# Gated three-branch attention encoder layer with a squared-ReLU feed-forward

A Trainium2 kernel in Tile, and a series of changes to it. Each change is traced through the code, then its result is given.

The kernel normalizes 512 tokens of width 1024, runs one memory attention and two biased self-attentions, gates and merges their projections, and adds a squared-ReLU feed-forward before a final norm. Most matmul operands are split into a high and a low `F32R` part, and `mm3` forms three matmul products in PSUM; some gate weight blocks use a seven-product scheme whose input forms `halves_of` prepares in `pieces`. Work is queued as `unit` entries that run in list order, with weight chunks fetched ahead, while `tick()` runs the delayed calls in `wlows`, `lows` and `soon`, mostly splits, and `flush` runs those in `later`, mostly PSUM readers. Tiles share slots by tag: `s4` has 21, `h2` 20, `blk` 8 and `raw` 2, and a slot returns when the last accessor of its tile is done. `InOrder` keeps the vector, scalar and tensor engines' instructions in program order, and the semaphores come from the tracked reads and writes of each tile.

## The inputs

The reference program's inputs, by name, type and shape:

~~~text
x_prompt: float32 [1, 256, 1024]
x_sample: float32 [1, 256, 1024]
mem_prompt: float32 [1, 256, 1024]
mem_sample: float32 [1, 256, 1024]
rel_bias: float32 [32, 20]
norm1_g: float32 [1, 1024]
w_in: float32 [1, 1024, 6656]
mem_norm_g: float32 [1, 1024]
w_mem_kv: float32 [1, 1024, 1024]
sink_logit: float32 [1, 8]
w_branch_a: float32 [1, 512, 1024]
w_branch_b: float32 [1, 256, 1024]
w_branch_m: float32 [1, 512, 1024]
w_out: float32 [1, 1024, 1024]
norm2_g: float32 [1, 1024]
w_up: float32 [1, 1024, 4096]
w_down: float32 [1, 4096, 1024]
final_norm_g: float32 [1024]
~~~

## The kernel

This version passes the check below. Parts that the changes do not touch are left out, as marked.

~~~python
import math
from contextlib import ExitStack
import numpy as np
import concourse.bass as bass
import concourse.tile as tile
from concourse import mybir
from concourse._compat import with_exitstack
F32 = mybir.dt.float32
F32R = mybir.dt.float32r
AF = mybir.ActivationFunctionType
ALU = mybir.AluOpType
AX = mybir.AxisListType
P = 128
D = 1024
KD = D // P
T = 512
NT = T // P
S = 256
EPS = 1e-6
NEG = -1e30
DIL = 4
NH_A, NH_B = 8, 4
NPH = 2 * DIL - 1
PH = 128
HD, HD_M = 64, 128
def _t5_bucket(rel):
    half = 16
    ret = (rel > 0).astype(np.int32) * half
    n = np.abs(rel)
    max_exact = half // 2
    large = max_exact + (np.log(np.maximum(n, 1) / max_exact) / np.log(1024 / max_exact)
                         * (half - max_exact)).astype(np.int32)
    large = np.minimum(large, half - 1)
    return (ret + np.where(n < max_exact, n, large)).astype(np.int32)
# ... lines 35 to 50 left out
    def __init__(self, tc, engine):
        self.tc, self.engine = tc, engine
    def __getattr__(self, name):
        method = getattr(self.engine, name)
        def call(*args, **kw):
            return self.tc.keep_in_program_order(method(*args, **kw))
        return call
@with_exitstack
def encoder_kernel(ctx: ExitStack, tc: tile.TileContext, a: dict, out: bass.AP):
    nc = tc.nc
    V, A, E = (InOrder(tc, e) for e in (nc.vector, nc.scalar, nc.tensor))
    G, SP = nc.gpsimd, nc.sync
    sb = ctx.enter_context(tc.tile_pool(name="sb", bufs=1))
    ps = ctx.enter_context(tc.tile_pool(name="ps", bufs=8, space=bass.MemoryType.PSUM))
    dr = ctx.enter_context(tc.tile_pool(name="dr", bufs=1, space=bass.MemoryType.DRAM))
    stages = ExitStack()
    at = [stages.enter_context(tc.tile_pool(name="at", bufs=1))]
    ctx.callback(stages.close)
    cnt = [0]
    def nm(s):
        cnt[0] += 1
        return f"{s}{cnt[0]}"
    def s4(s="s"):
        return sb.tile([P, 2, T], F32R, tag="s4", name=nm(s), bufs=21)
    def h2(s="h", dt=F32):
        return sb.tile([P, T], dt, tag="h2", name=nm(s), bufs=20)
    def bank(s="ps"):
        return ps.tile([P, 512], F32, tag="ps", name=nm(s))
    def const(s, shape, dt=F32):
        return sb.tile(shape, dt, name=s, tag=s, bufs=1)
    def small(s, n, bufs=6):
        return sb.tile([P, n], F32, tag=s, name=nm(s), bufs=bufs)
    def f(x):
        return x.bitcast(F32)
    def wide(s):
        return at[0].tile([P, 512], F32, tag="bias", name=nm(s), bufs=3, padded_shape=[P, 768])
    PHS = ((0, 4), (4, NPH))
# ... lines 88 to 97 left out
    def load_consts():
        SP.dma_start(ident, a["ident"])
        SP.dma_start(tab[0:32], a["rel_bias"])
        SP.dma_start(tab[32:36], a["neg"])
        SP.dma_start(sink, bass.AP(tensor=a["sink"].tensor, offset=a["sink"].offset, ap=[[0, P], [1, NH_A]]))
        for (f0, f1), o in zip(PHS, oh):
            SP.dma_start(o[0:36, :(f1 - f0) * PH], a["onehot"][:, f0 * PH:f1 * PH])
# ... lines 105 to 108 left out
    def unit(fn, *srcs):
        units.append((fn, srcs))
    def raw_tile():
        return sb.tile([P, 1024], F32, tag="raw", name=nm("raw"), bufs=2)
    def w_tile():
        return sb.tile([P, 1024], F32R, tag="w", name=nm("w"), bufs=10)
    sub = [V]
    def halves(raw, hi, lo, c):
        A.activation(hi[:, c], raw[:, c], AF.Copy)
        sub[0].tensor_tensor(lo[:, c], raw[:, c], f(hi[:, c]), op=ALU.subtract)
    def chunk(src, n=1024):
        raw, hi, lo = raw_tile(), w_tile(), w_tile()
        SP.dma_start(raw[:, :n], src)
        halves(raw, hi, lo, slice(0, n))
        return hi, lo
# ... lines 124 to 126 left out
    soon = []
    def tick():
        for todo in (wlows, lows, soon):
            now = todo[:]
            todo.clear()
            for fn in now:
                fn()
    def run():
# ... lines 135 to 137 left out
        for i, (fn, srcs) in enumerate(units):
            done += len(srcs)
            for fetch in (True, False):
# ... lines 141 to 146 left out
                if fetch:
                    fn(*got[i])
    def mm3(o, wh, wl, xh, xl, first, last, more=False):
        E.matmul(o, wh, xh, start=first, stop=False, skip_group_check=more)
        E.matmul(o, wh, xl, start=False, stop=False, skip_group_check=more)
        E.matmul(o, wl, xh, start=False, stop=last, skip_group_check=more)
    def fm(w, X, o):
        n = len(X)
        for k in range(n):
            c = slice(k * P, (k + 1) * P)
            mm3(o, w[0][:, c], w[1][:, c], X[k][:, 0], X[k][:, 1], k == 0, k == n - 1)
    def tm(X, srcs, n, after):
# ... lines 159 to 172 left out
        return [(lambda w, ts=range(NT), i=i: step(w, i, ts), (src, kk * n)) for i, src in enumerate(srcs)]
    def two(src, hi, lo, scale=None):
        A.activation(hi, src, AF.Copy, scale=1.0 if scale is None else scale)
        if scale is None:
            V.tensor_tensor(lo, src, f(hi), op=ALU.subtract)
        else:
            V.scalar_tensor_tensor(lo, src, scale, f(hi), op0=ALU.mult, op1=ALU.subtract)
    def square(accs, r, k, keep=False):
        q = h2("sq") if keep else r
        A.activation(q, r, AF.Square)
        if k < 2:
            accs.append(q)
        else:
            (G, V)[k % 2].tensor_tensor(accs[k % 2], accs[k % 2], q, op=ALU.add)
# ... lines 187 to 200 left out
    def rows_of(dg):
        p = bank()
        E.matmul(p, ones, dg, start=True, stop=True)
        rf = h2("rf")
        A.activation(rf, p, AF.Copy)
        return rf
    XM, RM, RX, X = [], [], [], []
    MK, MV, mr, pk, xs = [], [], [], [], []
    later = []
    def mem_load(*ks):
        for k in ks:
            r = h2("mr")
            SP.dma_start(r, a["memT"][:, k])
            RM.append(r)
    def mem_split(*ks):
        for k in ks:
            x = s4("m")
            A.activation(x[:, 0], RM[k], AF.Copy, scale=gains[:, 1, k:k + 1])
            V.scalar_tensor_tensor(x[:, 1], RM[k], gains[:, 1, k:k + 1], f(x[:, 0]), op0=ALU.mult,
                                   op1=ALU.subtract)
            XM.append(x)
    def mem_k(w, i, j):
# ... lines 223 to 231 left out
        for h in range(4):
            c = slice(j * 512 + h * P, j * 512 + (h + 1) * P)
            mm3(pk[h], w[0][:, c], w[1][:, c], x[:, 0], x[:, 1], k == 0, k == KD - 1)
    def x_load(*ks):
        for k in ks:
            r = h2("xr")
            SP.dma_start(r, a["xT"][:, k])
            RX.append(r)
    def mem_start():
        msq = []
        ws = [(raw_tile() if i < 2 else sb.tile([P, 1024], F32, tag="s4", name=nm("raw"), bufs=21),
# ... lines 243 to 245 left out
        def w_load(i, cs=(both,)):
            for c in cs:
                (SP if i else A).dma_start(ws[i][0][:, c], a["w_mem"][i][:, c])
# ... lines 249 to 280 left out
    def mem_last(w, rp, dg):
        mem_k(w[1:], 3, 1)
        mr.extend((rp, rows_of(dg)))
# ... lines 284 to 286 left out
    def mem_keys():
        for h in range(4):
            m = h2("mk")
            V.tensor_tensor(m, pk[h], mr[1], op=ALU.mult)
            MK.append(m)
    def mem_keys_split():
        for h in range(4):
            x = s4("mk")
            two(MK[h], x[:, 0], x[:, 1])
            MK[h] = x
    unit(mem_keys)
    def mem_v(t, p):
        m = s4("mv")
        two(p, m[:, 0], m[:, 1], mr[0][:, t:t + 1])
        MV.append(m)
    vu = tm(XM, [a["w_mem"][4 + i] for i in range(4)], 512, lambda t, p: later.append(lambda: mem_v(t, p)))
    def x_rows():
        xs.append(rows_of(xs[2][1]))
    def x_split(*ks):
        for k in ks:
            if k < KD:
# ... lines 308 to 314 left out
    def x_squares():
        for k in range(KD):
            square(xs, RX[k], k, True)
    unit(x_squares)
    unit(*vu[0])
    scr = dr.tile([20, NPH, PH], F32, name="scr")
    def tables():
        for (f0, f1), o in zip(PHS, oh):
            w = (f1 - f0) * PH
            p = bank()
            E.matmul(p[0:20, :w], tab, o[0:36, :w], start=True, stop=True)
            ts = wide("tb")
            V.tensor_copy(ts[0:20, :w], p[0:20, :w])
            tbs.append(ts)
    tbs = []
    def spread():
        for (f0, f1), ts in zip(PHS, tbs):
            for ph in range(f0, f1):
                n = 20 if ph == NPH // 2 else 12
                c = slice((ph - f0) * PH, (ph - f0 + 1) * PH)
                G.dma_start(scr[0:n, ph], ts[0:n, c])
# ... lines 336 to 348 left out
    def bias_rows(dst, h, hstep, nh, ph, nph):
        src = bass.AP(tensor=scr.tensor, offset=scr.offset + (h * NPH + ph) * PH,
                      ap=[[1, 64], [hstep * NPH * PH, nh], [PH, nph], [1, 64]])
        SP.dma_start(dst.rearrange("p h (r j) -> p h r j", j=64), src)
    def sm_tile():
        return at[0].tile([P, 2, 384], F32, tag="sp", name=nm("sp"), bufs=3)
    def bias_tile():
        return at[0].tile([P, 2, 384], F32, tag="bias", name=nm("bias"), bufs=3)
# ... lines 357 to 366 left out
    def exps(s, src, w, st, scale=1.0):
        for i in range(2):
            A.activation(s[:, i, :w], src(i), AF.Exp, bias=st[:, i:i + 1], scale=scale,
                         accum_out=st[:, 2 + i:3 + i])
    def norm(s, w, st):
        V.reciprocal(st[:, 6:8], st[:, 2:4])
        G.tensor_tensor(s[:, :, :w], s[:, :, :w], st[:, 6:8].unsqueeze(2).to_broadcast([P, 2, w]), op=ALU.mult)
    def turn(s, k0, n):
        b = bank("tp")
        for k in range(n):
            for i in range(2):
                E.transpose(b[:, (2 * k + i) * P:(2 * k + i + 1) * P], s[:, i, (k0 + k) * P:(k0 + k + 1) * P],
                            ident)
        return b
    OM, OA, OB = [None] * 4, [None] * 4, [None] * 2
    q_m, q_a, k_a, VA, VB, V12, QB = {}, {}, {}, [], [], {}, {}
    HALF = (slice(0, 64), slice(64, 128))
# ... lines 384 to 397 left out
        def s1():
            r["t"] = turn_two(r["s"])
# ... lines 400 to 409 left out
    def by64(x):
        return x.rearrange("p (r j) -> p r j", j=64)
    def turned(x):
        x = by64(x)
        return bass.AP(tensor=x.tensor, offset=x.offset + 63, ap=[*x.ap[:-1], [-1, 64]])
    def split_q(p, scale):
        QQ = s4("qq")
# ... lines 417 to 423 left out
    def split_k(p):
        KK, KL = s4("kk"), s4("kl")
# ... lines 426 to 432 left out
    def scores(o, QQ, KKL, e, b, i):
        c = slice(b * S + i * P, b * S + (i + 1) * P)
        k = slice(b * S, (b + 1) * S)
        for n, K in enumerate(KKL):
            E.matmul(o, QQ[:, e, c], K[:, e, k], start=(n == 0), stop=(n == 1))
    def turn_two(s):
        t = at[0].tile([P, 2, 512], F32R, tag="pT", name=nm("pT"), bufs=2)
        two(turn(s, 0, 2), t[:, 0], t[:, 1])
        return t
    def values(o, v, t, k, last):
        for n in range(2):
            E.matmul(o, v[k], t[:, n, k * S:(k + 1) * S], start=(k == n == 0), stop=last and n == 1)
    def head_out(o, r, O, e, b):
        if b == 0:
            r["sum"] = h2("sum")
        x = h2("lo")
        A.activation(x[HALF[0], :S], o[HALF[1], :S], AF.Copy)
        V.tensor_tensor(turned(r["sum"][HALF[e], b * S:(b + 1) * S]), by64(o[HALF[0], :S]), by64(x[HALF[0], :S]),
                        op=ALU.add)
        if b:
            h = r["sum"][HALF[e]]
            G.tensor_copy(O[HALF[e], 0], h)
            G.tensor_tensor(O[HALF[e], 1], h, f(O[HALF[e], 0]), op=ALU.subtract)
    def att_a(j, e):
        both = {}
        h = j + 4 * e
        def one(b):
            r = {}
            def s0():
                if b == 0:
                    both["bias"] = biases.pop(0)
                p = bank("sc").rearrange("p (i k) -> p i k", i=2)
                s, st = sm_tile(), small("st", 8)
                for i in range(2):
                    scores(p[:, i], q_a[j], k_a[0], e, b, i)
                for i in range(2):
                    V.tensor_tensor_reduce(s[:, i, :S], p[:, i], both["bias"][:, i, :S], scale=1.0,
                                           scalar=sink[:, h:h + 1], op0=ALU.add, op1=ALU.max,
                                           accum_out=st[:, 4 + i:5 + i])
                V.tensor_scalar(st[:, 0:2], st[:, 4:6], -1.0, None, op0=ALU.mult)
                exps(s, lambda i: s[:, i, :S], S, st)
                A.activation(st[:, 4:6], st[:, 0:2], AF.Exp, bias=sink[:, h:h + 1])
                V.tensor_tensor(st[:, 2:4], st[:, 2:4], st[:, 4:6], op=ALU.add)
                r["s"], r["norm"] = s, lambda: norm(s, S, st)
            def s1():
                r["t"] = turn_two(r["s"])
            def s2():
                o = bank("o")
                for k in range(2):
                    values(o[:, :S], [VA[2 * b + i][:, e] for i in range(2)], r["t"], k, k == 1)
                if OA[j] is None:
                    OA[j] = s4("oa")
                head_out(o, both, OA[j], e, b)
            return s0, lambda: r["norm"](), s1, s2
        return [one(b) for b in range(2)]
    def att_b(j, e):
# ... lines 489 to 491 left out
        def one(b):
            r = {}
            def s0():
# ... lines 495 to 497 left out
                for i in range(2):
                    p = bank("sc")
                    scores(p[:, :S], QB[j, 0, 0], QB[j, 0, 1], e, b, i)
                    for rl in range(2):
# ... lines 502 to 505 left out
                    V.tensor_tensor_reduce(s[:, i], p[:, :384], both["bias"][:, i], scale=1.0, scalar=NEG,
                                           op0=ALU.add, op1=ALU.max, accum_out=st[:, 4 + i:5 + i])
                V.tensor_scalar(st[:, 0:2], st[:, 4:6], -1.0, None, op0=ALU.mult)
                exps(s, lambda i: s[:, i], 384, st)
                r["s"], r["norm"] = s, lambda: norm(s, 384, st)
            def s1():
                r["t"] = turn_two(r["s"])
                r["t2"] = h2("pT")
                V.tensor_copy(r["t2"][:, :S], turn(r["s"], 2, 1)[:, :S])
            def s2():
                o = bank("o")
                v = [VB[2 * b + k][:, h] for k in range(2)]
                values(o[:, :S], v, r["t"], 0, False)
# ... lines 519 to 522 left out
                values(o[:, :S], v, r["t"], 1, True)
                if OB[j] is None:
                    OB[j] = s4("ob")
                head_out(o, both, OB[j], e, b)
            return s0, lambda: r["norm"](), s1, s2
        return [one(b) for b in range(2)]
    def flush(n=2):
        for fn in later[:n]:
            fn()
        del later[:n]
    def proj(src, use):
        def go(w):
            p = bank()
            fm(w, X, p)
            later.append(lambda: use(p))
        return go, (src,)
    QS = HD ** -0.5
    def put(d, k, scale=1.0, query=False):
        def use(p):
            d[k] = h2("q")
            A.activation(by64(d[k]), turned(p) if query else by64(p), AF.Copy, scale=scale)
        return use
    def put_split(d, k, how, *args):
        return lambda p: d.__setitem__(k, how(p, *args))
    def split_m(p):
        x = s4("qm")
        two(p, x[:, 0], x[:, 1])
        return x
# ... lines 551 to 559 left out
    GM = {}
    P_gm = [proj(a["w_g"][ff, 2], put(GM, ff)) for ff in range(KD)]
    def put_v1(t, p):
        if t % 2 == 0:
            va = h2("va", F32R)
            VA.extend(va.rearrange("p (t e n) -> p t e n", t=2, e=2)[:, i] for i in range(2))
        vb = h2("vb", F32R).rearrange("p (h n) -> p h n", h=4)
        VB.append(vb)
        for v, src, n in ((VA[t], p[:, :P], 2), (vb, p[:, P:384], 4)):
            two(src.rearrange("p (h n) -> p h n", h=n), v[:, :, :64], v[:, :, 64:])
    def put_v12(t, p):
        b, i = divmod(t, 2)
        for rl in range(2):
            v = at[0].tile([P, S], F32, tag="v12", name=nm("v12"), bufs=8)
            A.activation(v[HALF[0]], p[HALF[rl], :S], AF.Copy)
            V.tensor_copy(v[HALF[1]], p[HALF[rl], S:])
            V12[b, 2 * i + rl] = v
    def delayed(put):
        return lambda t, p: later.append(lambda: put(t, p))
    P_v1 = tm(X, [a["w_v1"][i] for i in range(4)], 384, delayed(put_v1))
    P_v2 = tm(X, [a["w_v2"][i] for i in range(4)], 512, delayed(put_v12))
    def late_pool():
        stages.close()
        at[0] = stages.enter_context(tc.tile_pool(name="ml", bufs=1))
    def block_tile():
        return at[0].tile([P, 1024], F32, tag="blk", name=nm("blk"), bufs=8)
    SEVEN = ("P1", "P2", "Q5", "Q3", "Q6", "P7", "Q4")
    ONTO = dict(P1="12", Q5="22", Q6="21")
    BANK = dict(P1="a", P2="a", Q5="d", Q3="d", Q6="c", P7="e", Q4="e")
    def halves_of(X, forms):
        u, l = slice(0, S), slice(S, 2 * S)
        kept = {}
        def pair():
            return h2("d").rearrange("p (j t) -> p j t", j=2)
        def parted(d, hi, lo):
            def upper():
                A.activation(hi, d, AF.Copy)
                lows.append(lambda: V.tensor_tensor(lo, d, f(hi), op=ALU.subtract))
            soon.append(upper)
        def put(S, j, d):
            hi, lo = (x[:, 512 * j:512 * j + 512].rearrange("p (j t) -> p j t", j=2) for x in forms[S])
            parted(d, hi, lo)
        def less(x, y, out):
            e = pair()
            V.tensor_tensor(e, f(x), f(y), op=ALU.subtract)
            V.tensor_tensor(out, e[:, 0], e[:, 1], op=ALU.add)
        def minus(x, d, out):
            V.tensor_tensor(out, f(x[:, 0]), d, op=ALU.subtract)
            V.tensor_tensor(out, out, f(x[:, 1]), op=ALU.add)
        def s1(j):
            d = kept[1, j] = pair()
            for i in range(2):
                k = 2 * j + i
                less(X[k][:, :, l], X[k + 4][:, :, l], d[:, i])
            put("Q5", j, d)
        def s2(j):
            d = kept[2, j] = pair()
            for i in range(2):
                minus(X[2 * j + i][:, :, u], kept[1, j][:, i], d[:, i])
            put("Q6", j, d)
        def s4_(j):
            d = pair()
            for i in range(2):
                minus(X[2 * j + i + 4][:, :, u], kept[2, j][:, i], d[:, i])
            put("Q3", j, d)
        def s3(j):
            for i in range(2):
                x, d = X[2 * j + i], pair()[:, 0]
                less(x[:, :, u], x[:, :, l], d)
                parted(d, x[:, 0, l], x[:, 1, l])
        return [lambda fn=fn, j=j: fn(j) for fn in (s1, s2, s4_, s3) for j in range(2)]
    def form_of(X, forms, n, k):
        if n in forms:
            return [x[:, k * S:(k + 1) * S] for x in forms[n]]
        kk, c = {"P1": (0, 0), "P2": (4, 0), "P7": (0, S), "Q4": (4, S)}[n]
        return [X[k + kk][:, i, c:c + S] for i in range(2)]
    def seven(X, forms, block, tiles, put, room=lambda n: h2("e")):
        t, banks, e = {}, {}, {}
        def by2(x):
            return x.rearrange("p (f n) -> p f n", f=2)
        def load():
            t["T"], t["C"] = tiles()
            SP.dma_start(by2(t["T"]), block("11"))
            SP.dma_start(by2(t["C"]), block("12"))
            G.dma_start(by2(t["C"]), block("22"), accum_op=ALU.add)
        def weights(n):
            hi, lo = w_tile(), w_tile()
            if n in ("P2", "Q3"):
                src = raw_tile()
                SP.dma_start(by2(src), block("21" if n == "P2" else "22"))
            else:
                src = t["C" if n == "P7" else "T"]
            A.activation(hi, src, AF.Copy)
            def low():
                V.tensor_tensor(lo, src, f(hi), op=ALU.subtract)
                if n in ONTO:
                    G.dma_start(by2(src), block(ONTO[n]), accum_op=ALU.add)
            wlows.append(low)
            return hi, lo
        def go(n, w):
            tick()
            new = n in ("P1", "Q5", "Q6", "P7")
            if new:
                banks[BANK[n]] = bank()
            b = banks[BANK[n]]
            for j in range(2):
                for k in range(4):
                    c = slice(j * 512 + k * P, j * 512 + (k + 1) * P)
                    xh, xl = form_of(X, forms, n, k)
                    mm3(b[:, j * S:(j + 1) * S], w[0][:, c], w[1][:, c], xh, xl, new and j == k == 0, k == 3, j > 0 or not new)
            flush(9)
            later.append(lambda: take(n, b))
        def take(n, b):
            def copy(name):
                e[name] = room(name)
                A.activation(e[name], b, AF.Copy)
            if n == "P1":
                copy("p")
            elif n == "P2":
                put("11", b)
            elif n == "Q5":
# ... lines 681 to 683 left out
            elif n == "Q6":
                v = e["21"] = room("21")
                V.tensor_tensor(v, b, e["p"], op=ALU.subtract)
                for m in ("12", "22"):
                    V.tensor_tensor(e[m], e[m], v, op=ALU.add)
                soon.append(lambda: put("12", e["12"]))
            elif n == "P7":
                V.tensor_tensor(e["22"], e["22"], b, op=ALU.subtract)
                soon.append(lambda: put("22", e["22"]))
            else:
                V.tensor_tensor(e["21"], b, e["21"], op=ALU.subtract)
                soon.append(lambda: put("21", e["21"]))
        return load, [(lambda w, n=n: go(n, w), (lambda n=n: weights(n),)) for n in SEVEN]
    XF = {}
    pieces = halves_of(X, XF)
    def early(i):
        if i == 0:
            XF["Q5"] = [sb.tile([P, 1024], F32R, tag="s4", name=nm("f"), bufs=21) for _ in range(2)]
        pieces[i]()
    att = ([att_m(h, b) for h in range(4) for b in range(2)]
           + [u for j in range(4) for e in range(2) for u in att_a(j, e)]
           + [u for j in range(2) for e in range(2) for u in att_b(j, e)])
    fill = (P_m[1:2] + [P_ka] + P_m[2:3] + P_a[0:1] + P_m[3:4] + P_v1
            + P_a[1:2] + P_v2 + P_a[2:3] + P_b[0:3] + P_a[3:4] + P_b[3:9]
            + P_b[9:12] + P_gm)
    wanted = [(j + 4 * e, 0) for j in range(4) for e in range(2)] + [(h, 1) for h in range(4)]
    unit(lambda: flush(9))
    unit(mem_keys_split)
    unit(lambda: ahead.__setitem__(0, 3))
    unit(lambda: sub.__setitem__(0, G))
    unit(*P_m[0])
    unit(flush)
    unit(*fill.pop(0))
    for n in range(len(att) + 3):
        if n % 2 == 0 and n >= 4 and wanted:
            unit(lambda hd=wanted.pop(0): fetch_bias(*hd))
        for stage, lag in ((3, 3), (1, 1), (2, 2), (0, 0)):
            if 0 <= n - lag < len(att):
                unit(att[n - lag][stage])
        unit(flush)
        if fill:
            unit(*fill.pop(0))
    unit(lambda: flush(9))
    unit(lambda: sub.__setitem__(0, V))
    while fill:
        unit(*fill.pop(0))
        unit(flush)
    MG, wb, sg = [], [], {}
    def start_late():
        late_pool()
        for n in ("Q6", "Q3"):
            XF[n] = [at[0].tile([P, 1024], F32R, tag="blk", name=nm("f"), bufs=8) for _ in range(2)]
    def gates(q, br):
        def block(n):
            k, f0 = int(n[0]) - 1, 4 * q + 2 * (int(n[1]) - 1)
            return a["w_g"][f0:f0 + 2, br, :, k * 512:(k + 1) * 512].rearrange("f p c -> p f c")
        def tiles():
            return block_tile(), block_tile()
        both = {}
        def room(n):
            if n == "p":
                return h2("e")
            if n[1] not in both:
                x = both[n[1]] = sb.tile([P, 2, T], F32, tag="s4", name=nm("g"), bufs=21)
                for j in range(2):
                    sg[4 * q + 2 * (int(n[1]) - 1) + j, br] = x[:, :, j * S:(j + 1) * S]
            return both[n[1]][:, int(n[0]) - 1]
        def put(n, x):
            A.activation(room(n), x, AF.Sigmoid)
        return seven(X, XF, block, tiles, put, room)
    def gate(w, ff, br):
        tick()
        p = bank()
        fm(w, X, p)
        g = h2("g")
        A.activation(g, p, AF.Sigmoid)
        sg[ff, br] = g.rearrange("p (i t) -> p i t", i=2)
    def memory_branch(w):
        tick()
        ff = len(MG)
        A.activation(GM[ff], GM[ff], AF.Sigmoid)
        p = bank()
        fm(w, OM, p)
        MG.append(GM[ff])
        flush(9)
        later.append(lambda: V.tensor_tensor(GM[ff], p, GM[ff], op=ALU.mult))
    def branches(ff, w, *more):
        tick()
        if more:
            wb[:] = more
        c0 = (ff % 4) * 256
        for br, (wh, wl, O) in enumerate(((*w, OA), (*(x[:, c0:c0 + 256] for x in wb[0]), OB))):
            p = bank()
            fm((wh, wl), O, p)
            flush(9)
            later.append(lambda br=br, p=p: gated(ff, br, p))
    def gated(ff, br, p):
        x, p, g = sg[ff, br], *(y.rearrange("p (i t) -> p i t", i=2) for y in (p, MG[ff]))
        V.tensor_tensor(x, p, x, op=ALU.mult)
        V.tensor_tensor(g, g, x, op=ALU.add)
    M = []
    def merge(*ks):
        for k in ks:
            x = s4("mg")
            A.activation(x[:, 0], MG[k], AF.Copy)
            V.tensor_tensor(x[:, 1], MG[k], f(x[:, 0]), op=ALU.subtract)
            M.append(x)
    def half_chunk(src):
        raw, hi, lo = raw_tile(), w_tile(), w_tile()
        SP.dma_start(raw[:, :512], src)
        A.activation(hi[:, :512], raw[:, :512], AF.Copy)
        wlows.append(lambda: V.tensor_tensor(lo[:, :512], raw[:, :512], f(hi[:, :512]), op=ALU.subtract))
        return hi[:, :512], lo[:, :512]
    unit(start_late)
    def branch_unit(ff):
        unit(lambda *w: branches(ff, *w), (lambda: half_chunk(a["w_bam"][ff][:, :512]),),
             *([(a["w_bb"][ff // 4],)] if ff % 4 == 0 else []))
    g4 = [gates(1, br) for br in range(2)]
    for ff in range(KD):
        unit(memory_branch, (lambda ff=ff: half_chunk(a["w_bam"][ff][:, 512:]),))
    for q in range(2):
        if q == 0:
            for ff in range(4):
                for br in range(2):
                    unit(lambda w, ff=ff, br=br: gate(w, ff, br), (a["w_g"][ff, br],))
                    unit(lambda i=2 * ff + br: early(i) if i < 6 else None)
                branch_unit(ff)
                if ff == 2:
                    for br in range(2):
                        unit(g4[br][0])
        for n in range(7 if q else 0):
            for br in range(2):
                unit(*g4[br][1][n])
                if n == 1:
                    unit(pieces[6 + br])
        for ff in range(4, 8) if q else ():
            branch_unit(ff)
            if ff == 4:
                unit(lambda: merge(*range(4)))
            if ff > 5:
                unit(lambda ff=ff: merge(ff - 2))
    unit(lambda: (flush(9), merge(6, 7)))
    X1, H = [], []
    def out_proj(*ws):
        tick()
        n = len(ws)
        ps_ = [bank() for _ in ws]
        for ks in (range(KD),) if n == 1 else (range(KD // 2), range(KD // 2, KD)):
            for w, p in zip(ws, ps_):
                for k in ks:
                    c = slice(k * P, (k + 1) * P)
                    mm3(p, w[0][:, c], w[1][:, c], M[k][:, 0], M[k][:, 1], k == 0, k == KD - 1)
        for p in ps_:
            ff = len(H)
            r = h2("xr")
            A.dma_start(r, a["xT"][:, ff])
            V.tensor_tensor(r, p, r, op=ALU.add)
            X1.append(r)
            x = s4("h")
            A.activation(x[:, 0], r, AF.Copy, scale=gains[:, 2, ff:ff + 1])
            V.scalar_tensor_tensor(x[:, 1], r, gains[:, 2, ff:ff + 1], f(x[:, 0]), op0=ALU.mult,
                                   op1=ALU.subtract)
            H.append(x)
    unit(out_proj, *[(a["w_o"][ff],) for ff in range(3)])
    for ff in range(3, KD):
        unit(out_proj, (a["w_o"][ff],))
    NC = 8
    ss = const("ss", [P, NT, 2])
    rr = const("rr", [P, NT, 2])
    fs = const("fs", [P, NT, 3])
    fr = const("fr", [P, NT])
    x1d = dr.tile([NT, P, D], F32, name="x1d")
    def turn_x1(t, hh):
        b = bank("tp")
        for i in range(4):
            E.transpose(b[:, i * P:(i + 1) * P], X1[4 * hh + i][:, t * P:(t + 1) * P], ident)
        x = h2("xt")
        A.activation(x, b, AF.Copy)
        A.activation(h2("junk"), b, AF.Square, accum_out=ss[:, t, hh:hh + 1])
        A.dma_start(x1d[t, :, hh * 512:(hh + 1) * 512], x)
    def inv_ms():
        r, n = rr[:, :, 0], rr[:, :, 1]
        V.tensor_tensor(r, ss[:, :, 0], ss[:, :, 1], op=ALU.add)
        V.tensor_scalar(r, r, 1.0 / D, EPS, op0=ALU.mult, op1=ALU.add)
        V.reciprocal(r, r)
        V.tensor_scalar(n, r, -1.0, None, op0=ALU.mult)
    UP, blocks = {}, {}
    up_bank = {}
    def up(w, ff, half):
        tick()
        if half == 0:
            up_bank[ff] = w, bank()
        w, p = up_bank[ff]
        for k in range(4 * half, 4 * half + 4):
            c = slice(k * P, (k + 1) * P)
            mm3(p, w[0][:, c], w[1][:, c], H[k][:, 0], H[k][:, 1], k == 0, k == KD - 1)
        flush(9)
        if half:
            later.append(lambda: put_up(ff, p))
    def put_up(ff, p):
        c, m = divmod(ff, 4)
        if m % 2 == 0:
            UP[c, m // 2] = sb.tile([P, 2, T], F32, tag="s4", name=nm("u"), bufs=21)
        r, u = h2("r"), UP[c, m // 2][:, m % 2]
        A.activation(r, p, AF.Relu)
        A.activation(u, r, AF.Square)
        if c == NC - 1:
            x = s4("f")
            A.activation(x[:, 0], u, AF.Copy)
            lows.append(lambda: V.tensor_tensor(x[:, 1], u, f(x[:, 0]), op=ALU.subtract))
            LAST.append(x)
    LAST = []
    def block(c, n):
        k, h = ((0, 0), (0, 1), (1, 0), (1, 1))[("11", "12", "21", "22").index(n)]
        return a["w_dn"][c // 2, h, 2 * (c % 2) + k]
    def load_blocks(c):
        if c in blocks:
            return
        t = {n: block_tile() for n in "T2BC"}
        for n, b in (("T", "11"), ("2", "21"), ("C", "12"), ("B", "22")):
            SP.dma_start(t[n], block(c, b))
        G.dma_start(t["C"], block(c, "22"), accum_op=ALU.add)
        blocks[c] = t
    def parts(c, n):
        def go():
            load_blocks(c)
            hi, lo = w_tile(), w_tile()
            src = blocks[c][n[0]]
            A.activation(hi, src, AF.Copy)
            def low():
                V.tensor_tensor(lo, src, f(hi), op=ALU.subtract)
                if n[1:]:
                    G.dma_start(src, block(c, n[1:]), accum_op=ALU.add)
            wlows.append(low)
            return hi, lo
        return go
    forms = {}
    def form(c, name):
        lo, hi = UP[c, 0], UP[c, 1]
        A11, A21, A12, A22 = lo[:, :, :S], lo[:, :, S:], hi[:, :, :S], hi[:, :, S:]
        def less(u, v):
            d = h2("f").rearrange("p (j t) -> p j t", j=2)
            V.tensor_tensor(d, u, v, op=ALU.subtract)
            return d
        if name in ("P1", "P2", "Q4"):
            src = {"P1": A11, "P2": A12, "Q4": A22}[name]
        elif name == "Q5":
            src = forms[c, "S1"] = less(A21, A22)
        elif name == "Q6":
            src = forms[c, "S2"] = less(A11, forms.pop((c, "S1")))
        elif name == "P7":
            src = less(A11, A21)
        else:
            src = less(A12, forms.pop((c, "S2")))
        x = s4("f")
        xh, xl = (x[:, i].rearrange("p (j t) -> p j t", j=2) for i in range(2))
        forms[c, name] = x
        def upper():
            A.activation(xh, src, AF.Copy)
            lows.append(lambda: V.tensor_tensor(xl, src, f(xh), op=ALU.subtract))
        upper() if name in ("P1", "P2", "Q4") else soon.append(upper)
    acc, banks = {}, {}
    def add_to(k, i, p, op=ALU.add):
        if (k, i) in acc:
            V.tensor_tensor(acc[k, i], acc[k, i], p, op=op)
        else:
            acc[k, i] = h2("acc")
            A.activation(acc[k, i], p, AF.Copy, scale=1.0 if op == ALU.add else -1.0)
    PRODUCTS = dict(P1=("T12", "a", "V", -1), P2=("2", "a", "11", 1), Q5=("T22", "d", "G", 1),
                    Q6=("T21", "c", "V", 1), P7=("C", "e", "G", -1), Q3=("B", "d", "12", 1), Q4=("T", "e", "21", 1))
    def product(w, c, name):
        tick()
        _, bk, to, sign = PRODUCTS[name]
        x = forms.pop((c, name))
        new = name in ("P1", "Q5", "Q6", "P7")
        for i in range(2):
            if new:
                banks[bk, i] = bank()
            p = banks[bk, i]
            for j in range(2):
                t = slice(j * S + i * P, j * S + (i + 1) * P)
                k = slice(j * 512, (j + 1) * 512)
                mm3(p, x[:, 0, t], x[:, 1, t], w[0][:, k], w[1][:, k], new and j == 0, j == 1, not new)
        flush(9)
        ps_ = [banks[bk, i] for i in range(2)]
        if c == NC - 2 and to in ("11", "12", "21"):
            later.append(lambda: sum_in(to, lambda i: ps_[i]))
        else:
            later.append(lambda: [add_to(to, i, ps_[i], ALU.add if sign > 0 else ALU.subtract) for i in range(2)])
    xt, gf, kept = {}, [], {}
    def fetch_x1():
        for t in range(NT):
            xt[t] = block_tile().rearrange("p (h n) -> p h n", h=2)
            SP.dma_start(xt[t], x1d[t].rearrange("p (h n) -> p h n", h=2))
        g = sb.tile([P, 2, 512], F32, tag="s4", name=nm("gf"), bufs=21)
        SP.dma_start(g, bass.AP(tensor=a["gf"].tensor, offset=a["gf"].offset, ap=[[0, P], [T, 2], [1, T]]))
        gf.append(g)
    def scaled(y, t, src, less=0):
        V.scalar_tensor_tensor(y, src, rr[:, t, less:less + 1], y, op0=ALU.mult, op1=ALU.add)
    def sum_in(n, src, less=0):
        for i in range(2):
            t = 2 * (n[0] == "2") + i
            scaled(xt[t][:, int(n[1]) - 1], t, src(i), less)
    def combine(n, k, less=0):
        sum_in(n, lambda i: acc[k, i], less)
    def down(p, t, hh, ks, n0=0, n1=512):
        c = slice(t * P, (t + 1) * P)
        for k in ks:
            x, w = LAST[k], kept[k // 2, hh]
            n = slice((k % 2) * 512 + n0, (k % 2) * 512 + n1)
            mm3(p, x[:, 0, c], x[:, 1, c], w[0][:, n], w[1][:, n], k == 0, k == 3)
    def last_down(hh, ts, n0=0, n1=512, part=0):
        flush(9)
        tick()
        ps_ = {t: bank()[:, :n1 - n0] for t in ts}
        for ks in ((0, 1, 2), (3,)) if len(ts) > 1 else (range(4),):
            for t in ts:
                down(ps_[t], t, hh, ks, n0, n1)
        for t in ts:
            later.append(lambda t=t, p=ps_[t]: finish(t, hh, p, n0, n1, hh + part))
        t = ts[-1]
        if hh and t and n1 - n0 == 512:
            later.append(lambda: scale_out(t - 1))
        if hh and not part:
            later.append(lambda: squares(t))
        if hh and n1 == 512:
            later.append(lambda: factor(t))
        if hh == 0 or t == 0:
            later.append(lambda: gained(t + hh * NT - 1))
    def finish(t, hh, p, n0, n1, at_):
        y, q = xt[t][:, hh, n0:n1], h2("junk")[:, n0:n1]
        scaled(y, t, p)
        if at_ < 2:
            A.activation(q, y, AF.Square, accum_out=fs[:, t, at_:at_ + 1])
        else:
            V.tensor_tensor_reduce(q, y, y, scale=1.0, scalar=fr[:, t:t + 1], op0=ALU.mult, op1=ALU.add,
                                   accum_out=fs[:, t, at_:at_ + 1])
    def squares(t):
        V.tensor_scalar(fr[:, t:t + 1], fs[:, t, 0:1], fs[:, t, 1:2], D * EPS, op0=ALU.add, op1=ALU.add)
    def gained(t):
        y = xt[t][:, 0]
        V.tensor_tensor(y, y, gf[0][:, 0], op=ALU.mult)
    def factor(t):
        r = fr[:, t:t + 1]
        G.tensor_tensor(r, fs[:, t, 2:3] if t == NT - 1 else r, mhalf[:, 0:1], op=ALU.pow)
    def scale_out(t):
        r = fr[:, t:t + 1]
        A.activation(xt[t][:, 0], xt[t][:, 0], AF.Copy, scale=r)
        V.scalar_tensor_tensor(xt[t][:, 1], xt[t][:, 1], r, gf[0][:, 1], op0=ALU.mult, op1=ALU.mult)
        for hh in range(2):
            (A, SP)[hh].dma_start(out[t * P:(t + 1) * P, hh * 512:(hh + 1) * 512], xt[t][:, hh])
    ORDER = ("P1", "P2", "Q5", "Q6", "P7", "Q3", "Q4")
    SUMMED = {1: ("12", "12"), 2: ("11", "11"), 3: ("21", "21"), 4: ("12", "V"), 5: ("21", "V", 1), 6: ("22", "G")}
    def make(c, n):
        unit(lambda: form(c, ORDER[n]))
    for c in range(NC):
        for h in range(8):
            ff, half = 4 * c + h // 2, h % 2
            unit(lambda *w, ff=ff, half=half: up(w[0] if w else None, ff, half), *([(a["w_up"][ff],)] if half == 0 else []))
            if c == 0:
                unit(lambda h=h: turn_x1(h % 4, h // 4))
            if h == 1 and c < NC - 1:
                unit(lambda c=c: load_blocks(c))
            if h == 7 and c == NC - 2:
                unit(fetch_x1)
            if c == NC - 1 and h == 6:
                unit(lambda: ahead.__setitem__(0, 2))
            if c == NC - 1 and h in SUMMED:
                unit(lambda n=SUMMED[h]: later.append(lambda: combine(*n)))
            if c and h < 7:
                for n in ((1, 2) if h == 0 else (h + 2,)):
                    if n < 7:
# ... lines 1056 to 1064 left out
    unit(lambda: later.append(lambda: combine("22", "V")))
    unit(lambda: A.activation(gf[0], gf[0], AF.Copy, scale=math.sqrt(D)))
    for t in (2, 3):
        unit(lambda t=t: last_down(0, (t,)))
# ... lines 1069 to 1076 left out
def _tokens(x):
    return x.reshape(S // DIL, DIL, D).transpose(1, 0, 2).reshape(S, D)
def _cols(w, n):
    return w.reshape(KD, P, n, P).transpose(2, 1, 0, 3).reshape(n, P, KD * P)
def _rows(w):
    return w.reshape(4, 2, P, -1).transpose(0, 2, 1, 3).reshape(4, P, -1)
def _layout(i):
# ... lines 1084 to 1087 left out
    x = np.concatenate([_tokens(i["x_prompt"]), _tokens(i["x_sample"])])
    o["xT"] = x.T.reshape(KD, P, T).transpose(1, 0, 2)
    m = np.concatenate([i["mem_prompt"][0], i["mem_sample"][0]])
    o["memT"] = m.T.reshape(KD, P, T).transpose(1, 0, 2)
    o["gains"] = np.stack([i["norm1_g"][0], i["mem_norm_g"][0], i["norm2_g"][0]]).reshape(3, KD, P).transpose(2, 0, 1)
    o["gf"] = i["final_norm_g"].reshape(1, D)
    o["sink"] = i["sink_logit"].reshape(1, NH_A)
# ... lines 1095 to 1111 left out
    o["w_b"] = _cols(np.concatenate(tiles, 1), 12)
    o["w_g"] = np.stack([_cols(g, 8) for g in (ga, gb, gm)], 1)
    wa = i["w_branch_a"][0].reshape(2, 4, 64, D).transpose(1, 0, 2, 3).reshape(4, P, 8, P)
    wm = i["w_branch_m"][0].reshape(4, P, 8, P)
    o["w_bam"] = np.concatenate([wa, wm]).transpose(2, 1, 0, 3).reshape(8, P, 8 * P)
    o["w_bb"] = i["w_branch_b"][0].reshape(2, P, 2, 4, P).transpose(2, 1, 3, 0, 4).reshape(2, P, 8 * P)
    o["w_o"] = _cols(i["w_out"][0], 8)
    o["w_up"] = _cols(i["w_up"][0], 32)
    o["w_dn"] = i["w_down"][0].reshape(4, 4, 2, P, 2, 512).transpose(0, 4, 1, 3, 2, 5).reshape(4, 2, 4, P, 1024)
    return {k: np.ascontiguousarray(v) for k, v in o.items()}
def kernel(**inputs):
# ... lines 1123 to 1126 left out
    for name, v in _layout({k: np.asarray(v) for k, v in inputs.items()}).items():
        arrays["in_" + name] = v
        args[name] = nc.dram_tensor("in_" + name, v.shape, mybir.dt.from_np(v.dtype), kind="ExternalInput").ap()
    out = nc.dram_tensor("out", (T, D), F32, kind="ExternalOutput").ap()
# ... lines 1131 to 1136 left out
~~~

## The check

Each version is built for the chip and then run in the instruction-level simulator with its race detector on. The run must end, and the outputs must be finite and agree with the reference within bounds. A version can fail by a data race (a PSUM bank conflict among them), a semaphore race, a deadlock, NaN or inf, wrong values, a read of memory that it has not written, or a refusal by the build. The simulator fills memory that was never written with NaN and refuses most reads of bytes that still belong to an earlier tile. Tile gives a tile its slot at its first write; tiles of one tag take their slots in the order in which the code first writes them, while other ready work may be reordered; a deadlock over slots is found when the kernel is built.

## Change 1, to the kernel above

~~~diff
--- before.py
+++ after.py
@@ -806,7 +806,7 @@
             for ff in range(4):
                 for br in range(2):
                     unit(lambda w, ff=ff, br=br: gate(w, ff, br), (a["w_g"][ff, br],))
-                    unit(lambda i=2 * ff + br: early(i) if i < 6 else None)
+                    unit(lambda i=2 * ff + br: early(i))
                 branch_unit(ff)
                 if ff == 2:
                     for br in range(2):
@@ -814,10 +814,9 @@
         for n in range(7 if q else 0):
             for br in range(2):
                 unit(*g4[br][1][n])
-                if n == 1:
-                    unit(pieces[6 + br])
-        for ff in range(4, 8) if q else ():
-            branch_unit(ff)
+        for ff in range(4 * q, 4 * q + 4):
+            unit(lambda *w, ff=ff: branches(ff, *w), (lambda ff=ff: half_chunk(a["w_bam"][ff][:, :512]),),
+                 *([(a["w_bb"][q],)] if ff % 4 == 0 else []))
             if ff == 4:
                 unit(lambda: merge(*range(4)))
             if ff > 5:
~~~

The change lets `early` run all eight entries of `pieces`, one after each gate, drops the later `pieces[6 + br]` units, and queues `branches` from a `range(4 * q, 4 * q + 4)` loop for both values of `q`. Two things are to be checked: whether each `ff` passes through `branches` and `gated` exactly once, and whether every `gate` reads `X` before `s3`'s results replace its lower token half.

`branch_unit(ff)` still stands inside `for ff in range(4)`, and for `q == 0` the new `range(4 * q, 4 * q + 4)` loop yields 0 to 3 again. Each `gated(ff, br, p)` for these `ff` is queued twice, the second time behind `early(7)`. All eight `g` tiles in `sg` therefore keep an accessor still to come. With the eight `GM` tiles they take 16 of the 20 `h2` slots.

`early(6)` is `s3(0)` and stands between the last two gates. The `tick()` of `gate(w, 3, 1)` runs its `upper` copies, so `fm` reads replaced high parts in the lower halves of `X[0]` and `X[1]`, an arithmetic fault that the build does not look for. The matching subtractions now sit in `lows`, holding two `d` tiles: 18.

`early(7)`, `s3(1)`, comes before another `tick()`. Its first `less` leaves one `d`, 19; its second writes `e`, 20; then `out` needs a 21st slot. `V` keeps program order, and the subtractions, `gated`, `merge` and the read of `e` all stand at or behind that instruction. Nothing can free a slot, so the build stops.

Verdict: it deadlocks.

Result: the version deadlocked.

~~~text
DeadlockException: Deadlock detected!
Tile blk858_4866 (needed by I-4870, InstDMACopy from kernel.py::903) is waiting for a slot of tag 'blk' of pool 'ml' (bufs=8); all of that tag's slots are held by blk673_3665, blk674_3666, blk675_3670, blk676_3671, f577_3153, f578_3154, f579_3155, f580_3156.
Tile raw705_3826 (needed by I-3829, InstDMACopy from kernel.py::793) is waiting for a slot of tag 'raw' of pool 'sb' (bufs=2); all of that tag's slots are held by raw697_3789, raw702_3821.
[cut]
~~~

## Change 2, to the kernel above

~~~diff
--- before.py
+++ after.py
@@ -806,18 +806,15 @@
             for ff in range(4):
                 for br in range(2):
                     unit(lambda w, ff=ff, br=br: gate(w, ff, br), (a["w_g"][ff, br],))
-                    unit(lambda i=2 * ff + br: early(i) if i < 6 else None)
-                branch_unit(ff)
-                if ff == 2:
-                    for br in range(2):
-                        unit(g4[br][0])
+                    unit(lambda i=2 * ff + br: early(i))
+            for br in range(2):
+                unit(g4[br][0])
         for n in range(7 if q else 0):
             for br in range(2):
                 unit(*g4[br][1][n])
-                if n == 1:
-                    unit(pieces[6 + br])
-        for ff in range(4, 8) if q else ():
-            branch_unit(ff)
+        for ff in range(4 * q, 4 * q + 4):
+            unit(lambda *w, ff=ff: branches(ff, *w), (lambda ff=ff: half_chunk(a["w_bam"][ff][:, :512]),),
+                 *([(a["w_bb"][q],)] if ff % 4 == 0 else []))
             if ff == 4:
                 unit(lambda: merge(*range(4)))
             if ff > 5:
~~~

The change runs all eight `pieces` through `early`, one after each of the first eight gates, and moves the `g4` loads and `branches` 0 to 3 after those gates. Two things are to be checked: whether the 20 `h2` slots cover the gate tiles, `GM` and the `pair()` tiles alive together, and whether `gate(w, 3, 1)` reads `X` before the copies that `s3` queues in `soon` write into it.

`h2` is declared with `bufs=20`. `GM` holds eight tiles until `merge`, and `gate` adds one `g` per call. `gated`, which last uses a `g`, is queued by `branches`, now behind all eight gates, so 16 slots stay taken. `early(6)`, `s3(0)`, writes two `d` tiles; the `tick()` of the eighth gate runs their `upper` copies and only then puts their subtractions into `lows`. The next `tick()` is in `branches`, so they make 18 when `early(7)` runs.

`s3(1)` first writes an `e` and a `d`, and the `e` is freed: 19. Its second `less` writes another `e`, 20, and the following `V.tensor_tensor(out, e[:, 0], e[:, 1], op=ALU.add)` wants a 21st. Its own `e` is freed only by that instruction; the subtractions, the `gated` calls and `merge` come later on `V`, which keeps program order. The circle is closed.

For the second place, that same `tick()` precedes `fm` in `gate(w, 3, 1)`, so the matmuls read replaced high parts of `X[0]` and `X[1]`. The deadlock is found at build, before any value exists.

Verdict: it deadlocks.

Result: the version deadlocked.

~~~text
DeadlockException: Deadlock detected!
Tile raw682_3698 (needed by I-3701, InstDMACopy from kernel.py::793) is waiting for a slot of tag 'raw' of pool 'sb' (bufs=2); all of that tag's slots are held by raw666_3642, raw679_3693.
Tile blk835_4740 (needed by I-4744, InstDMACopy from kernel.py::901) is waiting for a slot of tag 'blk' of pool 'ml' (bufs=8); all of that tag's slots are held by blk673_3655, blk674_3656, blk675_3660, blk676_3661, f577_3153, f578_3154, f579_3155, f580_3156.
[cut]
~~~

## Change 3, to the kernel above

~~~diff
--- before.py
+++ after.py
@@ -721,6 +721,8 @@
             if 0 <= n - lag < len(att):
                 unit(att[n - lag][stage])
         unit(flush)
+        if n > len(att):
+            unit(lambda i=n - len(att) - 1: (early(i), tick()))
         if fill:
             unit(*fill.pop(0))
     unit(lambda: flush(9))
@@ -751,13 +753,6 @@
         def put(n, x):
             A.activation(room(n), x, AF.Sigmoid)
         return seven(X, XF, block, tiles, put, room)
-    def gate(w, ff, br):
-        tick()
-        p = bank()
-        fm(w, X, p)
-        g = h2("g")
-        A.activation(g, p, AF.Sigmoid)
-        sg[ff, br] = g.rearrange("p (i t) -> p i t", i=2)
     def memory_branch(w):
         tick()
         ff = len(MG)
@@ -795,29 +790,25 @@
         wlows.append(lambda: V.tensor_tensor(lo[:, :512], raw[:, :512], f(hi[:, :512]), op=ALU.subtract))
         return hi[:, :512], lo[:, :512]
     unit(start_late)
-    def branch_unit(ff):
-        unit(lambda *w: branches(ff, *w), (lambda: half_chunk(a["w_bam"][ff][:, :512]),),
-             *([(a["w_bb"][ff // 4],)] if ff % 4 == 0 else []))
-    g4 = [gates(1, br) for br in range(2)]
+    g4 = {(q, br): gates(q, br) for q in range(2) for br in range(2)}
+    for br in range(2):
+        unit(g4[0, br][0])
     for ff in range(KD):
         unit(memory_branch, (lambda ff=ff: half_chunk(a["w_bam"][ff][:, 512:]),))
+        if ff in (1, 4):
+            unit(pieces[2 + ff // 4])
     for q in range(2):
+        for n in range(7):
+            for br in range(2):
+                unit(g4[q, br][1][n][0], g4[q, br][1][n][1])
+                if q == 0 and n in (0, 2):
+                    unit(pieces[4 + n + br])
         if q == 0:
-            for ff in range(4):
-                for br in range(2):
-                    unit(lambda w, ff=ff, br=br: gate(w, ff, br), (a["w_g"][ff, br],))
-                    unit(lambda i=2 * ff + br: early(i) if i < 6 else None)
-                branch_unit(ff)
-                if ff == 2:
-                    for br in range(2):
-                        unit(g4[br][0])
-        for n in range(7 if q else 0):
             for br in range(2):
-                unit(*g4[br][1][n])
-                if n == 1:
-                    unit(pieces[6 + br])
-        for ff in range(4, 8) if q else ():
-            branch_unit(ff)
+                unit(g4[1, br][0])
+        for ff in range(4 * q, 4 * q + 4):
+            unit(lambda *w, ff=ff: branches(ff, *w), (lambda ff=ff: half_chunk(a["w_bam"][ff][:, :512]),),
+                 *([(a["w_bb"][q],)] if ff % 4 == 0 else []))
             if ff == 4:
                 unit(lambda: merge(*range(4)))
             if ff > 5:
~~~

The change computes the first four gate chunks with `gates(0, br)` instead of `gate`, and spreads `pieces` over the attention's last steps, the memory branches and the first seven-product pass. Two things are to be checked: whether every reader of the original lower halves of `X[0]` to `X[3]` precedes `s3`'s overwrite, and whether the 21 `s4` slots hold `XF["Q5"]` and the new `sg` tiles beside the other live tiles.

`len(att)` is 8 + 16 + 8 = 32, so `early(0)` and `early(1)`, the `s1` calls, run at `n` 33 and 34. They and the last `P_gm` projections read original lower halves, and `fill` is empty before `start_late`. `gate` is deleted. `pieces[6]` and `pieces[7]`, the `s3` calls, each follow one `Q5` product of the first pass. From there `form_of` takes lower halves only for `P7`, which wants the difference `s3` stores, and for `Q4`, which reads `X[4]` to `X[7]`. The ticks of the two `Q3` products complete the copies and subtractions before `P7`.

The last `scores` is queued at `n` 31. At `n` 33, `X` has 8 `s4` tiles, `OM` 4, `OA` 4, `OB` 2 and `XF["Q5"]` 2: 20. `OM` is last read by the eighth `memory_branch`, leaving 16 before the first `room("11")`. `gates(0, br)` adds two tiles per branch: 20. Their final `gated` is flushed by the second pass's first `go`, ahead of its `room("11")`, so four return and four are taken: 20 of 21 again. In the first pass `h2` holds eight `GM` tiles, two `e` copies of `P1` and at most five `pair()` tiles: 15 of 20. `blk` holds four form tiles and four `T` and `C` tiles, 8 of 8; the first pass's last `low` runs in a `go` ahead of the second pass's loads.

Verdict: it passes the check.

Result: the version passed the check.

## Change 4, to the kernel above

~~~diff
--- before.py
+++ after.py
@@ -795,9 +795,6 @@
         wlows.append(lambda: V.tensor_tensor(lo[:, :512], raw[:, :512], f(hi[:, :512]), op=ALU.subtract))
         return hi[:, :512], lo[:, :512]
     unit(start_late)
-    def branch_unit(ff):
-        unit(lambda *w: branches(ff, *w), (lambda: half_chunk(a["w_bam"][ff][:, :512]),),
-             *([(a["w_bb"][ff // 4],)] if ff % 4 == 0 else []))
     g4 = [gates(1, br) for br in range(2)]
     for ff in range(KD):
         unit(memory_branch, (lambda ff=ff: half_chunk(a["w_bam"][ff][:, 512:]),))
@@ -806,18 +803,15 @@
             for ff in range(4):
                 for br in range(2):
                     unit(lambda w, ff=ff, br=br: gate(w, ff, br), (a["w_g"][ff, br],))
-                    unit(lambda i=2 * ff + br: early(i) if i < 6 else None)
-                branch_unit(ff)
-                if ff == 2:
-                    for br in range(2):
-                        unit(g4[br][0])
+                    unit(lambda i=2 * ff + br: early(i))
+            for br in range(2):
+                unit(g4[br][0])
         for n in range(7 if q else 0):
             for br in range(2):
                 unit(*g4[br][1][n])
-                if n == 1:
-                    unit(pieces[6 + br])
-        for ff in range(4, 8) if q else ():
-            branch_unit(ff)
+        for ff in range(4 * q, 4 * q + 4):
+            unit(lambda *w, ff=ff: branches(ff, *w), (lambda ff=ff: half_chunk(a["w_bam"][ff][:, :512]),),
+                 *([(a["w_bb"][q],)] if ff % 4 == 0 else []))
             if ff == 4:
                 unit(lambda: merge(*range(4)))
             if ff > 5:
~~~

The change deletes `branch_unit`, queues `branches` 0 to 3 and the `g4` loads after the first eight gates, and runs all eight `pieces` through `early`. Two things are to be checked: whether the lower token halves of `X[0]` and `X[1]` keep their values until the last `gate` has read them, and whether `s3`'s `pair()` tiles can get `h2` slots while all eight gate tiles await `gated`.

The gate loop ends with `gate(w, 3, 0)`, `early(6)`, `gate(w, 3, 1)`, `early(7)`. `early(6)` is `s3(0)`, which puts two `upper` copies into `soon`; the eighth gate calls `tick()` before `fm(w, X, p)`, so they write `x[:, 0, l]` of `X[0]` and `X[1]` first. That gate multiplies replaced high parts. This fault needs a run to appear, and the build does not get that far.

The `h2` tag has 20 slots. Eight `GM` tiles wait for `merge` and eight `g` tiles for `gated`, which only the later `branches` units queue: 16. The eighth gate's `tick()` ran `upper` last, so the subtractions of `s3(0)` entered `lows` for the next `tick()`, inside `branches`; their two `d` tiles make 18.

`s3(1)` on `X[2]` finishes one `d`, 19, and on `X[3]` `less` writes `e`, 20. The add into `out` needs one slot more. It is itself the reader that would free `e`, and the subtractions, `gated` and `merge` all follow it on `V`, kept in program order. Each waits for the add and the add waits for one of them, so the build deadlocks.

Verdict: it deadlocks.

Result: the version deadlocked.

~~~text
DeadlockException: Deadlock detected!
Tile raw682_3698 (needed by I-3701, InstDMACopy from kernel.py::793) is waiting for a slot of tag 'raw' of pool 'sb' (bufs=2); all of that tag's slots are held by raw666_3642, raw679_3693.
Tile blk835_4740 (needed by I-4744, InstDMACopy from kernel.py::898) is waiting for a slot of tag 'blk' of pool 'ml' (bufs=8); all of that tag's slots are held by blk673_3655, blk674_3656, blk675_3660, blk676_3661, f577_3153, f578_3154, f579_3155, f580_3156.
[cut]
~~~
